# A change to a kernel

A Trainium2 kernel in Tile. Each change is traced through the code before it is run; then its result is given, and at the end why.

## The inputs

From the reference program:

~~~python
D_MODEL = 1024
BATCH = 1
SEQ = 512
DEPTH = 1
GRID_W = 64
CTX_LEN = 256
D_MIX = D_MODEL
RET_HEADS = 4
RET_WIDTH = D_MIX // 2
RET_DK = RET_WIDTH // RET_HEADS
RET_DV = RET_WIDTH // RET_HEADS
GLA_HEADS = 4
GLA_WIDTH = D_MIX - RET_WIDTH
GLA_DV = GLA_WIDTH // GLA_HEADS
GLA_DK = GLA_DV // 2
GLA_RANK = 16
GLA_GATE_NORM = 16.0
CHUNK = 64
ROPE_BASE = 10000.0
N_KEYS = 128
N_EXPERTS = N_KEYS * N_KEYS
PEER_HEADS = 8
PEER_TOPK = 16
PEER_DQ = 256
PEER_BLOCK = 128
N_MOD = 6
EPS = 1e-6
IN_SIZES = (RET_WIDTH, RET_WIDTH, RET_WIDTH, RET_WIDTH,
            GLA_HEADS * GLA_DK, GLA_HEADS * GLA_DK, GLA_WIDTH, GLA_WIDTH,
            GLA_RANK, GLA_RANK)
IN_COLS = sum(IN_SIZES)
kernel_name = "hymba_retention_gla_peer_dit"
F32 = jnp.float32
_drawn_inputs = setup_inputs
def setup_inputs(seed: int = 0) -> dict:
    key = jax.random.key(seed)
    ks = jax.random.split(key, 24)
    def nrm(k, shape, s):
        return jax.random.normal(k, shape, F32) * s
    base_logit = jnp.asarray(np.log(2.0 ** (5 + np.arange(RET_HEADS)) - 1.0), F32)[None, :]
    return {
        "x": nrm(ks[0], (BATCH, SEQ, D_MODEL), 1.0),
        "c": nrm(ks[1], (BATCH, D_MODEL), 1.0),
        "ctx": nrm(ks[2], (BATCH, CTX_LEN, D_MODEL), 1.0),
        "c_ctx": nrm(ks[3], (D_MODEL,), 1.0),
        "w_mod": nrm(ks[4], (DEPTH, D_MODEL, N_MOD * D_MODEL), 0.5 * D_MODEL ** -0.5),
        "b_mod": nrm(ks[5], (DEPTH, N_MOD * D_MODEL), 0.02),
        "norm1_w": 1.0 + nrm(ks[6], (DEPTH, D_MODEL), 0.02),
        "norm2_w": 1.0 + nrm(ks[7], (DEPTH, D_MODEL), 0.02),
        "w_in": nrm(ks[8], (DEPTH, D_MODEL, IN_COLS), D_MODEL ** -0.5),
        "ret_decay_f": base_logit + nrm(ks[9], (DEPTH, RET_HEADS), 0.05),
        "ret_decay_b": base_logit + nrm(ks[10], (DEPTH, RET_HEADS), 0.05),
        "gla_gk_up_f": nrm(ks[11], (DEPTH, GLA_RANK, GLA_HEADS * GLA_DK), GLA_RANK ** -0.5),
        "gla_gk_bias_f": nrm(ks[12], (DEPTH, GLA_HEADS * GLA_DK), 0.1),
        "gla_gk_up_b": nrm(ks[13], (DEPTH, GLA_RANK, GLA_HEADS * GLA_DK), GLA_RANK ** -0.5),
        "gla_gk_bias_b": nrm(ks[14], (DEPTH, GLA_HEADS * GLA_DK), 0.1),
        "w_out": nrm(ks[15], (DEPTH, D_MIX, D_MODEL), D_MIX ** -0.5),
        "peer_w_q": nrm(ks[16], (DEPTH, D_MODEL, PEER_HEADS * PEER_DQ), D_MODEL ** -0.5),
        "peer_k1": nrm(ks[17], (DEPTH, PEER_HEADS, N_KEYS, PEER_DQ // 2), (PEER_DQ // 2) ** -0.5),
        "peer_k2": nrm(ks[18], (DEPTH, PEER_HEADS, N_KEYS, PEER_DQ // 2), (PEER_DQ // 2) ** -0.5),
        "peer_down": nrm(ks[19], (DEPTH, N_EXPERTS, D_MODEL), D_MODEL ** -0.5),
        "peer_up": nrm(ks[20], (DEPTH, N_EXPERTS, D_MODEL), 0.5),
        "norm_f_w": 1.0 + nrm(ks[21], (D_MODEL,), 0.02),
    }
def setup_inputs(seed=0):
    import zlib
    import numpy as np
    out = dict(_drawn_inputs(seed))
    spreads = {}
    factors = {'norm1_w': 5.008,
     'norm2_w': 4.359,
     'gla_gk_bias_f': 7.261,
     'gla_gk_up_b': 2.714,
     'gla_gk_bias_b': 7.12,
     'norm_f_w': 2.741}
    for name, (base, spread) in spreads.items():
        noise = np.random.default_rng([zlib.crc32(name.encode()), seed]).standard_normal(out[name].shape)
        drawn = base * np.exp(spread * noise) if base else spread * noise
        out[name] = __import__('jax').numpy.asarray(drawn.astype(out[name].dtype))
    for name, factor in factors.items():
        out[name] = (out[name] * factor).astype(out[name].dtype)
    return out
~~~

## The kernel

This version passes the check below. Parts that the changes do not touch are left out, as marked.

~~~python
from contextlib import ExitStack
import numpy as np
import concourse.bass as bass
import concourse.tile as tile
from concourse import mybir
from concourse.masks import make_identity
F32 = mybir.dt.float32
F32R = mybir.dt.float32r
F16 = mybir.dt.float16
I32 = mybir.dt.int32
U32 = mybir.dt.uint32
AF = mybir.ActivationFunctionType
ALU = mybir.AluOpType
AX = mybir.AxisListType
P = 128
D = 1024
KT = 8
L = 512
LC = 256
H = 8
NEG = -3.0e38
EPS = 1e-6
GS = 1024.0
NB = 128
ROWS = ((0, 1, 16, 0), (1, 1, 8, 16), (2, 2, 5, 24), (4, 4, 3, 34), (8, 8, 1, 46))
NCAND = 54
ROWS8 = ((0, 1, 8, 0, 0, 0), (1, 1, 4, 8, 16, 0), (2, 2, 2, 12, 24, 5), (4, 4, 1, 16, 34, 3))
NC8 = 20
TB = 16
PG = P
NT = L - PG
NS = H * 16
TG = 32
AHEAD = (3, 4, 4, 4, 4, 4, 4, 4, 4, 4, 4, 4, 4, 4, 4, 4)
NTURN, NLEFT = 8, 12
DOTS_H, DOTS_G = 8, 40
def body(nc, tc, a, out, dbg=None):
    V, S, G, T, Y = nc.vector, nc.scalar, nc.gpsimd, nc.tensor, nc.sync
    MUL, ADD, SUB = ALU.mult, ALU.add, ALU.subtract
    es = ExitStack()
    def pool(name, bufs=1, **kw):
        return tc.tile_pool(name=name, bufs=bufs, **kw)
    def open_pool(name, bufs=1, **kw):
        return es.enter_context(pool(name, bufs, **kw))
# ... lines 45 to 47 left out
    psum = front.enter_context(pool("psf", space=bass.MemoryType.PSUM))
    banks = {"px": 4, "pc": 2, "ps": 2}
    def ps(name, tag="ps"):
        return psum.tile([P, 512], F32, tag=tag, name=name, bufs=banks[tag])
    def show(name, ap):
        if dbg is not None and name in dbg:
            Y.dma_start(dbg[name], ap)
    def mm3(o, ah, al, bh, bl, start, stop):
        T.matmul(o, ah, bh, start=start, stop=False)
        T.matmul(o, ah, bl, start=False, stop=False)
        T.matmul(o, al, bh, start=False, stop=stop)
    def split(hi, lo, src):
        S.activation(hi, src, AF.Copy)
        V.tensor_tensor(lo, src, hi.bitcast(F32), SUB)
    ident = cst.tile([P, P], F32, name="ident")
    make_identity(nc, ident)
    ones = cst.tile([P, P], F32, name="ones")
    V.memset(ones, 1.0)
    onesd = cst.tile([P, 1], F32, name="onesd")
    V.memset(onesd, 1.0 / D)
    onesh = cst.tile([P, 1], F32, name="onesh")
    V.memset(onesh, 1.0 / P)
    epsc = cst.tile([P, 1], F32, name="epsc")
    V.memset(epsc, EPS)
    onec = cst.tile([P, 1], F32, name="onec")
    V.memset(onec, 1.0)
    bmod = cst.tile([P, 48], F32, name="bmod")
    norms = cst.tile([P, 3, KT], F32, name="norms")
    modx = cst.tile([P, 48], F32, name="modx")
    modc = cst.tile([P, 16], F32, name="modc")
    a1x = cst.tile([P, KT], F32, name="a1x")
    a1c = cst.tile([P, KT], F32, name="a1c")
    a2x = cst.tile([P, KT], F32, name="a2x")
    g2s = cst.tile([P, KT], F32, name="g2s")
    g2d = drp.tile([KT, P], F32, name="g2d")
    fe = front.enter_context(pool("fe"))
    wk = front.enter_context(pool("wk", 2))
    early = ExitStack()
    ea = early.enter_context(pool("ea"))
    eps = ExitStack()
    def tmp_tile(name, n=L):
        return wk.tile([P, n], F32, tag="t", name=name, bufs=4)
    ctxT = ea.tile([P, KT, LC], F32, name="ctxT")
    xs = fe.tile([P, KT, L], F32, tag="og", name="xs")
    sx = fe.tile([P, D], F32, name="sx")
    scol = ea.tile([P, KT, 32], F32, name="scol")
    G.memset(scol, 0.0)
    ccol = ea.tile([P, KT, 2], F32, name="ccol")
    Y.dma_start(ccol, a["c_col"])
    Y.dma_start(bmod, a["bmodT"])
    Y.dma_start(norms, a["norms"])
    S.activation(scol[:, :, 0:2], ccol, AF.Silu)
    for k in range(0, KT, 2):
        Y.dma_start(xs[:, k:k + 2], a["xT"][:, k:k + 2])
    Y.dma_start(ctxT, a["ctxT"])
    wmas = []
    def wma_load():
        wmas.append(ea.tile([P, KT, 256], F32, name="wma", bufs=5))
        Y.dma_start(wmas[-1], a["wmoda"][len(wmas) - 1])
    wr0 = []
    def win0_load():
        wr0.append(wk.tile([P, 2, 512], F32, tag="wr", name="wr", bufs=3))
        Y.dma_start(wr0[-1], a["win"][0, len(wr0) - 1])
    wlr = wk.tile([P, KT, P], F32, tag="wr", name="wlr", bufs=3)
    wma_load()
    Y.dma_start(wlr, a["wlr"])
    win0_load()
    for i in range(3):
        wma_load()
    win0_load()
    def mod_later(j):
        wm = wk.tile([P, D], F32, tag="wr", name="wm", bufs=3)
        Y.dma_start(wm, a["wmodT"][j])
        V.scalar_tensor_tensor(wm, wm, 1.0, sx, MUL, MUL, accum_out=modx[:, j:j + 1])
    later = list(range(16, 48))
    def mods_step(n):
        for _ in range(n):
            if later:
                mod_later(later.pop(0))
    hxh = fe.tile([P, KT, L], F32R, name="hxh")
    hxl = fe.tile([P, KT, L], F32R, name="hxl")
    hch = fe.tile([P, KT, LC], F32R, tag="hch", name="hch")
    hcl = fe.tile([P, KT, LC], F32R, tag="hcl", name="hcl")
    def sumsq(acc, src, sq, first):
        if first:
            S.activation(acc, src, AF.Square)
        else:
            S.activation(sq, src, AF.Square)
            V.tensor_add(acc, acc, sq)
    def meansq(pt, terms):
        nc_ = terms[0].shape[-1] // P
        for i, sq in enumerate(terms):
            for c in range(nc_):
                T.matmul(pt[:, c:c + 1], sq[:, c * P:(c + 1) * P], onesd, start=(i == 0 and c == 0),
                         stop=(i == len(terms) - 1 and c == nc_ - 1))
    def sqrt_ahead(after):
        S.activation(cst.tile([P, 1], F32, tag="ahead", name="ahead"), after, AF.Sqrt, scale=0.0, bias=epsc)
    def inverse_rms(r, pt):
        S.activation(r, pt[:, :r.shape[-1]], AF.Sqrt, bias=epsc)
        V.reciprocal(r, r)
    def spread(pb, r, dg):
        nc_ = r.shape[-1]
        V.tensor_tensor(dg.rearrange("p (c j) -> p c j", j=P), ident[:, None, :].to_broadcast([P, nc_, P]),
                        r[:, :, None].to_broadcast([P, nc_, P]), MUL)
        T.matmul(pb[:, :nc_ * P], ones, dg, start=True, stop=True)
    def rstd(dst, pt, pb, dg, name):
        n = dst.shape[-1]
        r = cst.tile([P, n // P], F32, name=name)
        inverse_rms(r, pt)
        spread(pb, r, dg)
        S.activation(dst, pb[:, :n], AF.Copy)
        return dst
    sqrt_ahead(scol[:, 0, 0:1])
    sel = ea.tile([P, 2], F32, name="sel")
    V.tensor_reduce(sel, ident.rearrange("p (j c) -> p c j", j=4)[:, 0:2], AX.X, ADD)
    pmx = ps("pmx", "pc")
    def mod_first(k):
        for i in range(KT):
            j = 32 * (i % 4)
            T.matmul(pmx[j:j + 32, :256], scol[:, i], wmas[k][:, i], start=(i < 4), stop=(i >= 4))
        rma = ea.tile([P, 256], F32, name="rma", bufs=2)
        S.activation(rma, pmx[:, :256], AF.Copy)
        for c in range(2):
            T.matmul(pmx[:, 256 + 2 * c:258 + 2 * c], rma[:, c * P:(c + 1) * P], sel, start=True, stop=True)
        pm = pmx[:, 256:260].rearrange("p (s r) -> p s r", r=2)
        for r, m, o in ((1, modc, a1c), (0, modx, a1x)):
            V.tensor_tensor(m[:, k:k + 9:8], pm[:, :, r], bmod[:, k:k + 9:8], ADD)
            V.scalar_tensor_tensor(o[:, k:k + 1], m[:, 8 + k:9 + k], 1.0, norms[:, 0, k:k + 1], ADD, MUL)
    rsd = {}
    def rms_first(name, src, n):
        s2 = src.rearrange("p (a b) t -> p a (b t)", b=L // n)
        acc = ea.tile([P, L], F32, name="acc" + name)
        for k in range(KT * n // L):
            sumsq(acc, s2[:, k], k and tmp_tile("sq"), k == 0)
        pt = ps("ms")
        meansq(pt, [acc[:, i:i + n] for i in range(0, L, n)])
        rsd[name] = rstd(ea.tile([P, n], F32, name="rs" + name), pt, ps("rb", "px"), tmp_tile("dg", n), "r1" + name)
    rms_first("x", xs, L)
    mod_first(0)
    rms_first("c", ctxT, LC)
    def wpiece(src):
        wr = wk.tile([P, 2, 512], F32, tag="wr", name="wr", bufs=3)
        Y.dma_start(wr, src)
        return halves(wr)
    def halves(wr):
        wh = wk.tile([P, 2, 512], F32R, name="wh")
        wl = wk.tile([P, 2, 512], F32R, name="wl")
        split(wh, wl, wr)
        return wh, wl
    def group_start(ctx_cols):
        return [ps(f"px{i}", "px") for i in range(4)], [ps(f"pc{i}", "pc") for i in range(2)] if ctx_cols else None
    def group_piece(g, kp, px, pc, transposed, ctx_cols):
        wh, wl = wpiece(a["win"][g, kp])
        for kk in range(2):
            k = 2 * kp + kk
            st, sp = k == 0, k == KT - 1
            for i in range(4):
                s = slice(i * P, (i + 1) * P)
                if transposed:
                    mm3(px[i], wh[:, kk, s], wl[:, kk, s], hxh[:, k], hxl[:, k], st, sp)
                else:
                    mm3(px[i], hxh[:, k, s], hxl[:, k, s], wh[:, kk], wl[:, kk], st, sp)
            if ctx_cols:
                cs = slice(*ctx_cols)
                n = ctx_cols[1] - ctx_cols[0]
                for i in range(2):
                    s = slice(i * P, (i + 1) * P)
                    mm3(pc[i][:, :n], hch[:, k, s], hcl[:, k, s], wh[:, kk, cs], wl[:, kk, cs], st, sp)
    def group(g, transposed, ctx_cols=None):
        px, pc = group_start(ctx_cols)
        for kp in range(4):
            group_piece(g, kp, px, pc, transposed, ctx_cols)
            mods_step(2)
        return px, pc
    wlh = ea.tile([P, KT, P], F32R, name="wlh")
    wll = ea.tile([P, KT, P], F32R, name="wll")
    split(wlh, wll, wlr)
    plx, plc = ps("plx"), ps("plc")
    px = [ps(f"px{i}", "px") for i in range(4)]
    pc2 = ps("pc", "pc")
    pc = [pc2[:, :256], pc2[:, 256:]]
    whl = halves(wr0[0])
    for k in range(KT):
        kk = k % 2
        wh, wl = whl
        for src, n, a1, md, rs, hh, hl in ((ctxT, LC, a1c, modc, rsd["c"], hch, hcl), (xs, L, a1x, modx, rsd["x"], hxh, hxl)):
            tmp = tmp_tile("tmp")
            V.scalar_tensor_tensor(tmp[:, :n], src[:, k], a1[:, k:k + 1], rs[:, :n], MUL, MUL)
            S.activation(hh[:, k], tmp[:, :n], AF.Identity, bias=md[:, k:k + 1])
            V.scalar_tensor_tensor(hl[:, k], tmp[:, :n], md[:, k:k + 1], hh[:, k].bitcast(F32), ADD, SUB)
        if k + 4 < KT:
            wma_load()
        if k % 2 and k + 3 < KT:
            win0_load()
        if k + 1 < KT:
            mod_first(k + 1)
        mm3(plc[:, :LC], wlh[:, k], wll[:, k], hch[:, k], hcl[:, k], k == 0, k == KT - 1)
        mm3(plx, wlh[:, k], wll[:, k], hxh[:, k], hxl[:, k], k == 0, k == KT - 1)
        for i in range(4):
            s = slice(i * P, (i + 1) * P)
            mm3(px[i], wh[:, kk, s], wl[:, kk, s], hxh[:, k], hxl[:, k], k == 0, k == KT - 1)
        if k % 2 and k + 1 < KT:
            whl = halves(wr0[(k + 1) // 2])
        for i in range(2):
            s = slice(i * P, (i + 1) * P)
            mm3(pc[i], hch[:, k, s], hcl[:, k, s], wh[:, kk, 256:], wl[:, kk, 256:], k == 0 and i == 0, k == KT - 1 and i == 1)
    Y.dma_start(sx, a["c_row"].partition_broadcast(P))
    S.activation(sx, sx, AF.Silu)
    early.close()
    mixs = ExitStack()
    mx = mixs.enter_context(pool("mx"))
    lrT = mx.tile([64, L + LC], F32, tag="lr", name="lrT")
    V.memset(lrT, 1.0)
    gkx = mx.tile([64, 512], F32, tag="rope", name="gkx")
    Y.dma_start(gkx, a["gkx"])
    for r in (0, 32):
        S.activation(lrT[r:r + 16, L:], plc[r:r + 16, :LC], AF.Copy)
        S.activation(lrT[r:r + 16, :L], plx[r:r + 16], AF.Copy)
    gqk = mx.tile([P, 4, L], F32, tag="gqk", name="gqk")
    gqT, gkT = gqk[:, 0:2], gqk[:, 2:4]
    for i in range(2):
        S.activation(gqT[:, i], px[i], AF.Copy, scale=0.125)
        S.activation(gkT[:, i], px[2 + i], AF.Copy)
    kcu = mx.tile([P, 2, 256], F32, tag="qt", name="kcu")
    for i in range(2):
        S.activation(kcu[:, i], pc[i][:, :256], AF.Copy)
    lax = mx.tile([P, 4, 512], F32, tag="lax", name="lax")
    lac = mx.tile([P, 2, 512], F32, tag="lac", name="lac")
    gex = mx.tile([P, 4, 512], F32, tag="Sg", name="gex")
    gec = mx.tile([P, 2, 512], F32, tag="kt", name="gec")
    for i in (4, 5, 0, 1, 2, 3):
        ts = slice(i * P, (i + 1) * P)
        la, ge = (lax[:, i], gex[:, i]) if i < 4 else (lac[:, i - 4], gec[:, i - 4])
        pz = ps("pz")
        T.matmul(pz, lrT[:, ts], gkx, start=True, stop=True)
        V.tensor_single_scalar(la, pz, 0.0, ALU.min)
        V.scalar_tensor_tensor(ge, la, 2.0, pz, MUL, SUB)
        S.activation(ge, ge, AF.Exp)
    S.activation(gec, gec, AF.Ln, bias=onec)
    S.activation(gex, gex, AF.Ln, bias=onec)
    V.tensor_tensor(lac, lac, gec, SUB)
    for i in range(4):
        V.tensor_tensor(lax[:, i], lax[:, i], gex[:, i], SUB)
    tri = mx.tile([P, 5, P], F32, name="tri")
    Y.dma_start(tri, a["tri"])
    wctx = mx.tile([P, 2, 512], F32, tag="wctx", name="wctx")
    for i in range(2):
        pw = ps("pw")
        T.matmul(pw[:, :256], tri[:, 2], lac[:, i, :256], start=True, stop=(i == 1))
        if i == 0:
# ... lines 298 to 302 left out
    kcg = mx.tile([P, 2, 512], F32, tag="kc", name="kcg")
# ... lines 304 to 306 left out
    lg = mx.tile([P, 8], F32, name="lg")
    dec = mx.tile([P, 8], F32, name="dec")
    Y.dma_start(dec, a["decay"].partition_broadcast(P))
    ab = mx.tile([P, 8], F32, name="ab")
    u1 = mx.tile([P, 8], F32, name="u1")
    ln = mx.tile([P, 8], F32, name="ln")
    mz = mx.tile([P, 8], F32, name="mz")
    S.activation(ab, dec, AF.Abs)
    S.activation(ab, ab, AF.Exp, scale=-1.0)
# ... lines 316 to 318 left out
    V.tensor_single_scalar(mz, u1, 0.0, ALU.is_equal)
    V.tensor_tensor(u1, u1, mz, ADD)
    V.reciprocal(u1, u1)
    V.tensor_mul(ln, ln, u1)
    V.tensor_tensor(ln, ln, mz, ADD)
    V.tensor_mul(ln, ln, ab)
    V.scalar_tensor_tensor(lg, dec, 0.0, ln, ALU.min, SUB)
    pidx = mx.tile([P, 4], F32, name="pidx")
    Y.dma_start(pidx, a["pidx"])
    wret = mx.tile([P, 2, 2, 4], F32, name="wret")
# ... lines 329 to 333 left out
    gv = mx.tile([P, 4, 512], F32, tag="gv", name="gv")
    px, pc = group(1, False, (0, 512))
    for i in range(4):
        S.activation(gv[:, i], px[i], AF.Copy)
    vc = mx.tile([P, 2, 512], F32, tag="lac", name="vc")
    for i in range(2):
        S.activation(vc[:, i], pc[i], AF.Copy)
    S0 = mx.tile([P, 2, 2, P], F32, name="S0")
    for pr in range(2):
        vs = slice(pr * 256, (pr + 1) * 256)
        for d in range(2):
            fs = slice(d * 256 + pr * P, d * 256 + (pr + 1) * P)
            pst = ps("pst")
            for i in range(2):
                T.matmul(pst[:, :256], kcg[:, i, fs], vc[:, i, vs], start=(i == 0), stop=(i == 1))
            for e in range(2):
                es_ = slice(e * 64, (e + 1) * 64)
                S.activation(S0[es_, pr, d], pst[es_, e * P:(e + 1) * P], AF.Copy)
    og = fe.tile([P, 8, L], F32, tag="og", name="og")
    def head_norms(heads):
        pt = ps("pn")
        for i, h in enumerate(heads):
            sq = tmp_tile("sq")
            S.activation(sq, og[:, h], AF.Square)
            for c in range(4):
                T.matmul(pt[:, 4 * i + c:4 * i + c + 1], sq[:, c * P:(c + 1) * P], onesh, start=True, stop=True)
        r = cst.tile([P, 4 * len(heads)], F32, name=f"rh{heads[0]}")
        inverse_rms(r, pt)
        for i, h in enumerate(heads):
            pb = ps("pb")
            spread(pb, r[:, 4 * i:4 * i + 4], tmp_tile("dg"))
            V.tensor_mul(og[:, h], og[:, h], pb)
    for pr in range(2):
        Sg = mx.tile([P, 2, 8, P], F32, tag="Sg", name="Sg")
        qt = mx.tile([P, 2, L], F32, tag="qt", name="qt")
        kt = mx.tile([P, 2, L], F32, tag="kt", name="kt")
        EL = mx.tile([P, 2, 8], F32, name="EL")
        vs = slice(pr * 256, (pr + 1) * 256)
        def state(d, c):
            return S0[:, pr, d] if c == 7 * d else Sg[:, d, c]
        for d in range(2):
            fs = slice(d * 256 + pr * P, d * 256 + (pr + 1) * P)
            pg = ps("pg")
            for i in range(4):
                T.matmul(pg[:, i * P:(i + 1) * P], lax[:, i, fs], tri[:, d], start=True, stop=True)
            gs = tmp_tile("gs")
            S.activation(gs, pg, AF.Copy)
            ex = tmp_tile("ex")
            S.activation(ex, gs, AF.Exp)
            V.tensor_mul(qt[:, d], gqT[:, pr], ex)
            en = tmp_tile("en")
            S.activation(en, gs, AF.Exp, scale=-1.0)
            V.tensor_mul(kt[:, d], gkT[:, pr], en)
            g3 = gs.rearrange("p (c i) -> p c i", c=8)
            last = g3[:, :, 63:64] if d == 0 else g3[:, :, 0:1]
            S.activation(EL[:, d], last.rearrange("p c o -> p (c o)"), AF.Exp)
            df = tmp_tile("df")
            V.tensor_tensor(df.rearrange("p (c i) -> p c i", c=8), last.to_broadcast([P, 8, 64]), g3, SUB)
            S.activation(df, df, AF.Exp)
            V.tensor_mul(df, df, gkT[:, pr])
            ptr = ps("ptr")
            for i in range(4):
                T.transpose(ptr[:, i * P:(i + 1) * P], df[:, i * P:(i + 1) * P], ident)
            kn = wk.tile([P, 4, P], F32, name="kn")
            S.activation(kn, ptr.rearrange("p (i f) -> p i f", i=4), AF.Copy)
            us = wk.tile([P, 8, P], F32, tag="m4", name="us")
            for b in range(2):
                pus = [ps("pu") for e in range(2)]
                for x in range(2):
                    for e in range(2):
                        es_ = slice(e * 64, (e + 1) * 64)
                        T.matmul(pus[e][:, x * 256:(x + 1) * 256], kn[es_, 2 * b + x], gv[es_, 2 * b + x, vs], start=True, stop=True)
                us4 = us[:, 4 * b:4 * b + 4].rearrange("p (x e) f -> p x e f", x=2)
                for e in range(2):
                    pu4 = pus[e].rearrange("p (x e f) -> p x e f", x=2, e=2)
                    for h in range(2):
                        hs = slice(h * 64, (h + 1) * 64)
                        S.activation(us4[hs, :, e], pu4[hs, :, h], AF.Copy)
            for c in (range(7) if d == 0 else range(7, 0, -1)):
                n = c + 1 if d == 0 else c - 1
                V.scalar_tensor_tensor(Sg[:, d, n], state(d, c), EL[:, d, c:c + 1], us[:, c], MUL, ADD)
        both = [(e, 2 * pr + e, slice(e * 64, (e + 1) * 64)) for e in range(2)]
        pm = [[], []]
        for d in range(2):
            pscs = [ps("psc") for _ in both]
            for b in range(4):
                bs = slice(b * P, (b + 1) * P)
                for e, h, hs in both:
                    T.matmul(pscs[e][:, bs], kt[hs, d, bs], qt[hs, d, bs], start=True, stop=True)
            for e, h, hs in both:
                t1 = tmp_tile("pm").rearrange("p (b i) -> p b i", b=4)
                V.scalar_tensor_tensor(t1, pscs[e].rearrange("p (b i) -> p b i", b=4), 16.0,
                                       tri[:, d:d + 1].to_broadcast([P, 4, P]), MUL, MUL)
                pm[e].append(t1)
        pos = []
        for e, h, hs in both:
            V.tensor_tensor(pm[e][0], pm[e][0], pm[e][1], ADD)
            pos.append(ps("po"))
            for b in range(4):
                T.matmul(pos[e][:, b * P:(b + 1) * P], gv[:, b, h * P:(h + 1) * P], pm[e][0][:, b], start=(b == 0), stop=False)
        for c in range(8):
            for d in range(2):
                for e, h, hs in both:
                    T.matmul(pos[e][:, c * 64:(c + 1) * 64], state(d, c)[hs], qt[hs, d, c * 64:(c + 1) * 64],
                             start=False, stop=(c == 7 and d == 1))
        for e, h, hs in both:
            S.activation(og[:, 4 + h], pos[e], AF.Copy)
        head_norms((4 + 2 * pr, 5 + 2 * pr))
    rkT = mx.tile([P, 4, L], F32, name="rkT")
    rv = mx.tile([P, 4, 512], F32, name="rv")
    rope = mx.tile([P, 2, L], F32, tag="rope", name="rope")
    Y.dma_start(rope, a["rope"])
    def roped(dst, src):
        for i in range(4):
            sw = wk.tile([P, L], F32, name="sw")
            V.tensor_mul(sw[0:64], src[i][64:128], rope[64:128, 1])
            V.tensor_mul(sw[64:128], src[i][0:64], rope[0:64, 1])
            V.tensor_mul(dst[:, i], src[i], rope[:, 0])
            G.tensor_tensor(dst[:, i], dst[:, i], sw, ADD)
    px, pc = group(2, True, (0, 512))
    roped(rkT, px)
    kcr = mx.tile([P, 2, 2, 512], F32, tag="kc", name="kcr")
    for i in range(2):
        for d in range(2):
            V.tensor_tensor(kcr[:, d, i].rearrange("p (h f) -> p h f", h=4), pc[i].rearrange("p (h f) -> p h f", h=4),
                            wret[:, d, i][:, :, None].to_broadcast([P, 4, P]), MUL)
    px, pc = group(3, False, (0, 512))
    for i in range(4):
        S.activation(rv[:, i], px[i], AF.Copy)
    vcr = mx.tile([P, 2, 512], F32, tag="lac", name="vcr")
    for i in range(2):
        S.activation(vcr[:, i], pc[i], AF.Copy)
    Sr = mx.tile([P, 2, 4, P], F32, tag="wctx", name="Sr")
    for d in range(2):
        pst = ps("pst")
        for h in range(4):
            for i in range(2):
                T.matmul(pst[:, h * P:(h + 1) * P], kcr[:, d, i, h * P:(h + 1) * P], vcr[:, i, h * P:(h + 1) * P],
                         start=(i == 0), stop=(i == 1))
        S.activation(Sr[:, d], pst.rearrange("p (h f) -> p h f", h=4), AF.Copy)
    px, pc = group(4, True)
    rqT = fe.tile([P, 4, L], F32, tag="hch", name="rqT")
    roped(rqT, px)
    rel = mx.tile([P, 896], F32, tag="lr", name="rel")
    nlg = mx.tile([P, 4], F32, name="nlg")
    V.tensor_scalar_mul(nlg, lg[:, 4:8], -1.0)
    Y.dma_start(rel, a["rel"])
    toes = [fe.tile([P, 2, 896], F32, tag="hcl", name="toea"), mx.tile([P, 2, 896], F32, tag="lax", name="toeb")]
    for h in range(4):
        toe = toes[h // 2][:, h % 2]
        V.tensor_scalar(toe, rel, 0.0, lg[:, h:h + 1], ALU.max, MUL)
        tb = wk.tile([P, 896], F32, tag="m4", name="tb")
        V.tensor_scalar(tb, rel, 0.0, nlg[:, h:h + 1], ALU.min, MUL)
        V.tensor_tensor(toe, toe, tb, ADD)
        S.activation(toe, toe, AF.Exp)
        V.scalar_tensor_tensor(toe[:, 384:512], ident, 1.0, toe[:, 384:512], ADD, MUL)
    tpos = mx.tile([P, 2, L], F32, tag="kc", name="tpos")
    Y.dma_start(tpos, a["tpos"].partition_broadcast(P))
    for h in range(4):
        qd = []
        for d in range(2):
            w = tmp_tile("qdec")
            S.activation(w, tpos[:, d], AF.Exp, scale=lg[:, 4 * d + h:4 * d + h + 1])
            V.tensor_mul(w, w, rqT[:, h])
            qd.append(w)
        po = ps("po")
        for d in range(2):
            T.matmul(po, Sr[:, d, h], qd[d], start=(d == 0), stop=False)
        for b in range(4):
            psc = ps("psc", "pc")
            T.matmul(psc, rkT[:, h, b * P:(b + 1) * P], rqT[:, h], start=True, stop=True)
            pt = tmp_tile("pt")
            V.scalar_tensor_tensor(pt, psc, P ** -0.5, toes[h // 2][:, h % 2, 384 - P * b:896 - P * b], MUL, MUL)
            T.matmul(po, rv[:, b, h * P:(h + 1) * P], pt, start=False, stop=(b == 3))
        S.activation(og[:, h], po, AF.Copy)
    gates = []
    for g, tag in ((5, "gqk"), (6, "gv")):
        gt = mx.tile([P, 4, L], F32, tag=tag, name="gate")
        px, _ = group(g, True)
        for i in range(4):
            S.activation(gt[:, i], px[i], AF.Silu)
        gates.append(gt)
        if g == 5:
            head_norms((0, 1, 2, 3))
    mods_step(32)
    V.tensor_add(modx[:, 16:], modx[:, 16:], bmod[:, 16:])
    V.scalar_tensor_tensor(a2x, modx[:, 32:40], 1.0, norms[:, 1], ADD, MUL)
    V.tensor_scalar_mul(g2s, modx[:, 40:48], 1.0 / GS)
    Y.dma_start(g2d.rearrange("k p -> p k"), g2s)
    y = {}
    for g, th, tl in ((0, "hch", "hcl"), (1, "hxh", "hxl")):
        yh = fe.tile([P, 4, L], F32R, tag=th, name="yh")
        yl = fe.tile([P, 4, L], F32R, tag=tl, name="yl")
# ... lines 527 to 536 left out
    x2d = drp.tile([L // P, P, D], F32, name="x2d")
    xT = x2p.tile([P, KT, L], F32, name="xT")
    Y.dma_start(xT, a["xT"])
    rs2 = x2p.tile([P, L], F32, name="rs2")
    sqs = []
    for dh in range(2):
        px = [ps(f"px{i}", "px" if dh else "pc" if i < 2 else "ps") for i in range(4)]
        for mps in ((2,), (3,), (0, 1)):
            ws = [(2 * mp + kk, kk, *w) for mp in mps for w in [wpiece(a["wout"][dh, mp])] for kk in range(2)]
            for i, (k, kk, wh, wl) in [(i, w) for i in range(4) for w in ws] if len(mps) > 1 else [(i, w) for w in ws for i in range(4)]:
                s = slice(i * P, (i + 1) * P)
                mm3(px[i], wh[:, kk, s], wl[:, kk, s], *y[k], k == 4, k == 3)
        for i in range(4):
            k = 4 * dh + i
            V.scalar_tensor_tensor(xT[:, k], px[i], modx[:, 16 + k:17 + k], xT[:, k], MUL, ADD)
            if k == KT - 1:
                sqs.append(tmp_tile("sq"))
                S.activation(sqs[-1], xT[:, k], AF.Square)
                continue
            if k % 4 == 0:
                sqs.append(wk.tile([P, L], F32, tag="sw", name="acc2"))
            sumsq(sqs[-1], xT[:, k], k % 4 and tmp_tile("sq"), k % 4 == 0)
    show("x2", xT)
    pt2 = ps("ms2")
    meansq(pt2, sqs)
    rstd(rs2, pt2, ps("rb"), tmp_tile("dg"), "r2")
    front.close()
    psa = open_pool("psa", space=bass.MemoryType.PSUM)
# ... lines 565 to 570 left out
    hh = ff.tile([P, KT, L], F32R, name="hh")
    hl = ff.tile([P, KT, L], F32R, name="hl")
    act = open_pool("act", 4)
    ad = drp.tile([NB - NLEFT, P, NT], F32, name="ad")
    tk = ExitStack()
    tp = tk.enter_context(pool("tp"))
    eall = tp.tile([P, 4, H, 16], F32, name="eall")
    gall = tp.tile([P, 4, H, 16], F32, name="gall")
# ... lines 579 to 581 left out
    hg = tq.tile([P, KT, PG], F32, tag="hg", name="hg")
    for k in range(KT):
        tmp = tw.tile([P, L], F32, tag="qT", name="tmp")
        V.scalar_tensor_tensor(tmp, xT[:, k], a2x[:, k:k + 1], rs2, MUL, MUL)
        S.activation(hh[:, k], tmp, AF.Identity, bias=modx[:, 24 + k:25 + k])
        V.scalar_tensor_tensor(hl[:, k], tmp, modx[:, 24 + k:25 + k], hh[:, k].bitcast(F32), ADD, SUB)
        S.activation(hg[:, k], tmp[:, NT:], AF.Identity, bias=modx[:, 24 + k:25 + k])
    hr = ga.tile([P, D], F32, name="hr")
    for i in range(2):
        pt = ps("phr", "b")
        for k in range(4):
            T.transpose(pt[:, k * P:(k + 1) * P], hg[:, 4 * i + k], ident)
        S.activation(hr[:, 512 * i:512 * i + 512], pt, AF.Copy)
    def product(acc, src, p, tag, n):
        r = p.tile([P, KT, P], F32, tag=tag + "r", name=tag + "r", bufs=2 + (tag == "d"))
        Y.dma_start(r, src)
        rh = p.tile([P, KT, P], F32R, tag=tag + "h", name=tag + "h", bufs=2)
        rl = p.tile([P, KT, P], F32R, tag=tag + "l", name=tag + "l", bufs=2 + (tag == "d"))
        S.activation(rh, r, AF.Copy)
        V.tensor_tensor(rl, r, rh.bitcast(F32), SUB)
        for k in range(KT):
            mm3(acc, rh[:, k], rl[:, k], hh[:, k, :n], hl[:, k, :n], k == 0, k == KT - 1)
            if k % 2:
                yield
    def act_steps(i, at=None):
        pa = psa.tile([P, 512], F32, name="pa", bufs=2)[:, :NT]
        yield from product(pa, a["downT"][i], fw, "d", NT)
        if at is not None:
            S.activation(at, pa, AF.Gelu)
            return
        at = act.tile([P, NT], F32, name="at")
        S.activation(at, pa, AF.Gelu)
        S.dma_start(ad[i], at)
    def act_block(i):
        for _ in act_steps(i):
            pass
    nxt = 0
    def ahead(n):
        nonlocal nxt
        for _ in range(min(n, NB - NLEFT - nxt)):
            act_block(nxt)
            nxt += 1
    rows_e = ga.tile([P, NS], U32, name="rows_e")
    ag = ga.tile([P, NS], F32, name="ag")
    wg = ga.tile([P, NS], F32, name="wg")
    og_ = ga.tile([P, D], F32, name="og_")
    def row(table, s):
        r = ga.tile([P, D], F32, tag="row", name="row", bufs=6)
        G.indirect_dma_start(r, None, table, bass.IndirectOffsetOnAxis(rows_e[:, s:s + 1], 0))
        return r
    def row_steps():
        for s_ in range(NS):
            r = row(a["down"], s_)
            tc.keep_in_program_order(V.scalar_tensor_tensor(r, r, 1.0, hr, MUL, MUL, accum_out=ag[:, s_:s_ + 1]))
            yield
        S.activation(ag, ag, AF.Gelu)
        V.tensor_mul(wg, ag, wg)
        for s_ in range(NS):
            r = row(a["up"].rearrange("n p d -> (n p) d"), s_)
            w1 = wg[:, s_:s_ + 1]
            if s_:
                tc.keep_in_program_order(V.scalar_tensor_tensor(og_, r, w1, og_, MUL, ADD))
            else:
                V.tensor_scalar_mul(og_, r, w1)
            yield
    rowwise = row_steps()
    def rows_step(n):
        for _ in range(n):
            next(rowwise, None)
    keys = tq.tile([P, 16, P], F32, name="keys")
    Y.dma_start(keys, a["keysT"])
    ic = tq.tile([P, NCAND + NC8], F16, name="ic")
# ... lines 654 to 658 left out
    def query(blk):
        pq = ps("pq", "b")
        for _ in product(pq, a["wq"][blk], tq, "q", L):
            pass
        qTs[blk] = tw.tile([P, L], F32, name="qT")
        S.activation(qTs[blk], pq, AF.Copy)
    ex = tq.tile([P, 4, H, 16], F32, name="ex")
    query(0)
    for h in range(H):
        vv = tw.tile([P, 2, 4, 16], F32, name="vv")
        vi = tw.tile([P, 2, 4, 16], U32, name="vi")
        for half in range(2):
# ... lines 671 to 673 left out
            qT = qTs[blk]
            psc = ps("pks", "b")
            for t in range(4):
                T.matmul(psc[:, t * P:(t + 1) * P], qT[:, t * P:(t + 1) * P], keys[:, blk], start=True, stop=True)
            sc_ = tw.tile([P, 4, P], F32, name="sc_")
            S.activation(sc_, psc.rearrange("p (t n) -> p t n", t=4), AF.Copy)
            for t in range(4):
# ... lines 681 to 684 left out
                s2 = tw.tile([P, P], F32, name="s2")
# ... lines 686 to 690 left out
        fi = tw.tile([P, 2, 4, 16], F32, name="fi")
        G.tensor_scalar_mul(fi[:, 0], vi[:, 0], 128.0)
        G.tensor_copy(fi[:, 1], vi[:, 1])
        cs = tw.tile([P, 4, NCAND], F32, name="cs")
        ce = tw.tile([P, 4, NCAND + NC8], F32, name="ce")
        for src, dst, rows in ((vv, cs, ROWS), (fi, ce, ROWS + tuple((r[0], r[1], r[2], NCAND + r[3]) for r in ROWS8))):
            for a0, na, nb, off in rows:
                o = dst[:, :, off:off + na * nb].rearrange("p t (x y) -> p t x y", x=na)
                G.tensor_tensor(o, src[:, 0, :, a0:a0 + na][:, :, :, None].to_broadcast([P, 4, na, nb]),
                                src[:, 1, :, 0:nb][:, :, None, :].to_broadcast([P, 4, na, nb]), ADD)
        tv = gall[:, :, h]
        ti = tw.tile([P, 4, 16], U32, name="ti")
        for t in range(4):
            s3 = tw.tile([P, NCAND], F32, name="s3")
# ... lines 705 to 708 left out
            V.max_index(ti[:, t, 8:16], tv[:, t, 8:16], s3)
        G.tensor_tensor(ex[:, :, h], tv, tv[:, :, 0:1].to_broadcast([P, 4, 16]), SUB)
        if h == H - 1:
            S.activation(ex, ex, AF.Exp)
        tf = tw.tile([P, 2, 32, 2], F16, name="tf")
# ... lines 714 to 716 left out
        for half, (c0, nc_) in enumerate(((NCAND, NC8), (0, NCAND))):
            ks = slice(8 * half, 8 * half + 8)
            eq = tw.tile([P, 32 * NCAND], F16, name="eq")[:, :32 * nc_]
            V.tensor_tensor(eq.rearrange("p (k c q) -> p k c q", k=32, q=2),
                            ic[:, c0:c0 + nc_].rearrange("p (c q) -> p c q", q=2)[:, None].to_broadcast([P, 32, nc_ // 2, 2]),
                            tf[:, half, :, None, :].to_broadcast([P, 32, nc_ // 2, 2]), ALU.is_equal)
            pe = tw.tile([P, 32 * NCAND], F32, name="pe")[:, :32 * nc_]
            V.tensor_tensor(pe.rearrange("p (t k c) -> p t k c", t=4, k=8), eq.rearrange("p (t k c) -> p t k c", t=4, k=8),
                            ce[:, :, c0:c0 + nc_][:, :, None, :].to_broadcast([P, 4, 8, nc_]), MUL)
            V.tensor_reduce(eall[:, :, h, ks], pe.rearrange("p (t k c) -> p t k c", t=4, k=8), AX.X, ADD)
        V.tensor_copy(rows_e[:, 16 * h:16 * h + 16], eall[:, 3, h])
        pt = ps("px2", "b")
        for k in range(4):
            T.transpose(pt[:, k * P:(k + 1) * P], xT[:, 4 * (h % 2) + k, (h // 2) * P:(h // 2) * P + P], ident)
        xr = tw.tile([P, 512], F32, name="xr")
        S.activation(xr, pt, AF.Copy)
        Y.dma_start(x2d[h // 2, :, 512 * (h % 2):512 * (h % 2) + 512], xr)
    zs = tq.tile([P, 4, H], F32, name="zs")
    V.tensor_reduce(zs, ex, AX.X, ADD)
    V.reciprocal(zs, zs)
    V.tensor_tensor(gall, ex, zs[:, :, :, None].to_broadcast([P, 4, H, 16]), MUL)
    V.tensor_scalar_mul(wg, gall[:, 3].rearrange("p h k -> p (h k)"), GS)
    show("eall", eall)
# ... lines 740 to 744 left out
    gd = drp.tile([NT // TG, P, P, TG], F32, name="gd")
    eT = gw.tile([P, NT], F32, tag="o2", name="eT")
    gT = gw.tile([P, NT], F32, tag="on", name="gT")
    ahead(NTURN)
    for src, dst in ((eall, eT), (gall, gT)):
        pt = ps("ptr", "b")[:, :NT]
        for t in range(NT // P):
            T.transpose(pt[:, t * P:(t + 1) * P], src[:, t].rearrange("p h k -> p (h k)"), ident)
        V.tensor_copy(dst, pt)
    ei = gw.tile([P, NT], I32, tag="ow", name="ei")
    V.tensor_copy(ei, eT)
    ej = gw.tile([P, 2, NT], I32, tag="stg", name="ej")
    V.tensor_single_scalar(ej[:, 0], ei, 7, ALU.arith_shift_right)
    V.tensor_single_scalar(ej[:, 1], ei, 127, ALU.bitwise_and)
    ih = gp.tile([P, 2, NT], F16, name="ih")
    V.tensor_copy(ih, ej)
    gh = gp.tile([P, 2, NT], F16, name="gh")
    V.tensor_scalar_mul(gh[:, 0], gT, GS)
    V.scalar_tensor_tensor(gh[:, 1], gT, GS, gh[:, 0], MUL, SUB)
    io = gp.tile([P, P], F16, name="io")
    G.iota(io, [[1, P]], base=0, channel_multiplier=0, allow_small_or_imprecise_dtypes=True)
    i2 = gp.tile([P, 2, NT, 2], F16, name="i2")
    V.tensor_copy(i2, ih[:, :, :, None].to_broadcast([P, 2, NT, 2]))
    g2 = gp.tile([P, 2, NT, 2], F16, name="g2")
    V.tensor_copy(g2, gh[:, :, :, None].to_broadcast([P, 2, NT, 2]))
    def rows(ap):
        return ap.rearrange("p t (n q) -> p t n q", q=2)
    def wide(ap):
        return ap[:, :, None].to_broadcast([P, TB, P // 2, 2])
    def gate_products(stg, tb, o2, ow):
        for g in range(0, TB, 8):
            pg = psum.tile([P, 8, P], F32, tag="g", name="pgd", bufs=2)
# ... lines 777 to 786 left out
    def one_hots(tb):
        ts = slice(tb * TB, tb * TB + TB)
        o2 = gw.tile([P, TB, P], F16, name="o2")
        on = gw.tile([P, TB, P], F16, name="on")
        ow = gw.tile([P, 2, TB, P], F16, name="ow")
# ... lines 792 to 800 left out
    def acts():
        nonlocal nxt
        while nxt < NB - NLEFT:
            nxt += 1
            yield from act_steps(nxt - 1)
# ... lines 806 to 810 left out
    for tb in range(NT // TB):
        if tb % (TG // TB) == 0:
            stg = gw.tile([P, P, TG], F32, name="stg")
# ... lines 814 to 828 left out
    g2r = st.tile([P, D], F32, name="g2r", bufs=1)
    nfr = st.tile([P, D], F32, name="nfr", bufs=1)
    order = [*range(NB - NLEFT, NB), *range(NB - NLEFT)]
    def pair_steps(j):
        nonlocal gt
        i = order[2 * j]
        if j % 2 == 0:
            gt = st.tile([P, NT // TG, 4, TG], F32, name="gt", bufs=3)
            Y.dma_start(gt, gd[:, :, i:i + 4, :].rearrange("g p n t -> p g n t"))
        at = st.tile([P, 2, NT], F32, name="ae", bufs=4)
# ... lines 839 to 841 left out
        for x in range(2):
            if x and j >= NLEFT // 2:
                ur, uh, ul = [fw.tile([P, KT, P], t, tag="d" + n, name="d" + n, bufs=b).rearrange("p k e -> p (k e)")
                              for n, t, b in (("r", F32, 3), ("h", F32R, 2), ("l", F32R, 3))]
            else:
                ur, uh, ul = [st.tile([P, D], t, name="u" + n, bufs=3) for n, t in (("r", F32), ("h", F32R), ("l", F32R))]
# ... lines 848 to 856 left out
        wh = st.tile([P, 2, NT], F32R, name="wwh")
        wl = st.tile([P, 2, NT], F32R, name="wwl")
# ... lines 859 to 862 left out
    po = [psum.tile([P, D], F32, tag="po", name="po2", bufs=NT // P) for _ in range(NT // P)]
# ... lines 864 to 867 left out
    ss = cst.tile([P, 4, 3], F32, name="ss")
    def finish(tt, src, halves):
        xo = st.tile([P, D], F32, name="xo", bufs=4)
        Y.dma_start(xo, x2d[tt])
        yo = st.tile([P, D], F32, tag="ur", name="yo", bufs=3)
# ... lines 873 to 881 left out
        S.activation(s1, s1, AF.Sqrt, scale=1.0 / D, bias=epsc)
# ... lines 883 to 893 left out
        us, wh, wl = ready.pop(j)
# ... lines 895 to 919 left out
    same = (i[:, None] // 64) == (i[None, :] // 64)
# ... lines 921 to 945 left out
    def tr(m):
        return m.reshape(KT, P, -1).transpose(1, 0, 2)
# ... lines 948 to 975 left out
def kernel(**inputs):
# ... lines 977 to 980 left out
    args = {
        k: nc.dram_tensor(f"in_{k}", v.shape, mybir.dt.from_np(v.dtype), kind="ExternalInput").ap()
        for k, v in arrays.items()
    }
    out = nc.dram_tensor("out_0", (L // P, P, D), F32, kind="ExternalOutput").ap()
# ... lines 986 to 991 left out
~~~

## The check

Each version is built for the chip and then run in the instruction-level simulator with its race detector on. The run must end, and the outputs must be finite and agree with the reference within bounds. A version can fail by a data race, a semaphore race, a deadlock, NaN or inf, wrong values, a read of memory that it has not written, or a refusal by the build. The simulator fills memory that was never written with NaN and refuses most reads of bytes that still belong to an earlier tile. Tile gives a tile its slot at its first write; tiles of one tag take their slots in the order in which the code first writes them, while other ready work may be reordered; a deadlock over slots is found when the kernel is built.

## Change 1, to the kernel above

~~~diff
--- before.py
+++ after.py
@@ -99,7 +99,6 @@
     S.activation(scol[:, :, 0:2], ccol, AF.Silu)
     for k in range(0, KT, 2):
         Y.dma_start(xs[:, k:k + 2], a["xT"][:, k:k + 2])
-    Y.dma_start(ctxT, a["ctxT"])
     wmas = []
     def wma_load():
         wmas.append(ea.tile([P, KT, 256], F32, name="wma", bufs=5))
@@ -112,6 +111,7 @@
     wma_load()
     Y.dma_start(wlr, a["wlr"])
     win0_load()
+    Y.dma_start(ctxT, a["ctxT"])
     for i in range(3):
         wma_load()
     win0_load()
@@ -174,17 +174,17 @@
             V.tensor_tensor(m[:, k:k + 9:8], pm[:, :, r], bmod[:, k:k + 9:8], ADD)
             V.scalar_tensor_tensor(o[:, k:k + 1], m[:, 8 + k:9 + k], 1.0, norms[:, 0, k:k + 1], ADD, MUL)
     rsd = {}
-    def rms_first(name, src, n):
+    def rms_first(name, src, n, pt=None, pb=None):
         s2 = src.rearrange("p (a b) t -> p a (b t)", b=L // n)
         acc = ea.tile([P, L], F32, name="acc" + name)
         for k in range(KT * n // L):
             sumsq(acc, s2[:, k], k and tmp_tile("sq"), k == 0)
-        pt = ps("ms")
+        if pt is None:
+            pt, pb = ps("ms"), ps("rb", "px")
         meansq(pt, [acc[:, i:i + n] for i in range(0, L, n)])
-        rsd[name] = rstd(ea.tile([P, n], F32, name="rs" + name), pt, ps("rb", "px"), tmp_tile("dg", n), "r1" + name)
+        rsd[name] = rstd(ea.tile([P, n], F32, name="rs" + name), pt, pb, tmp_tile("dg", n), "r1" + name)
     rms_first("x", xs, L)
     mod_first(0)
-    rms_first("c", ctxT, LC)
     def wpiece(src):
         wr = wk.tile([P, 2, 512], F32, tag="wr", name="wr", bufs=3)
         Y.dma_start(wr, src)
@@ -226,31 +226,38 @@
     px = [ps(f"px{i}", "px") for i in range(4)]
     pc2 = ps("pc", "pc")
     pc = [pc2[:, :256], pc2[:, 256:]]
-    whl = halves(wr0[0])
-    for k in range(KT):
-        kk = k % 2
-        wh, wl = whl
-        for src, n, a1, md, rs, hh, hl in ((ctxT, LC, a1c, modc, rsd["c"], hch, hcl), (xs, L, a1x, modx, rsd["x"], hxh, hxl)):
-            tmp = tmp_tile("tmp")
-            V.scalar_tensor_tensor(tmp[:, :n], src[:, k], a1[:, k:k + 1], rs[:, :n], MUL, MUL)
-            S.activation(hh[:, k], tmp[:, :n], AF.Identity, bias=md[:, k:k + 1])
-            V.scalar_tensor_tensor(hl[:, k], tmp[:, :n], md[:, k:k + 1], hh[:, k].bitcast(F32), ADD, SUB)
-        if k + 4 < KT:
-            wma_load()
-        if k % 2 and k + 3 < KT:
-            win0_load()
-        if k + 1 < KT:
-            mod_first(k + 1)
+    def hidden(k, src, n, a1, md, rs, hh, hl):
+        tmp = tmp_tile("tmp")
+        V.scalar_tensor_tensor(tmp[:, :n], src[:, k], a1[:, k:k + 1], rs[:, :n], MUL, MUL)
+        S.activation(hh[:, k], tmp[:, :n], AF.Identity, bias=md[:, k:k + 1])
+        V.scalar_tensor_tensor(hl[:, k], tmp[:, :n], md[:, k:k + 1], hh[:, k].bitcast(F32), ADD, SUB)
+    whs = [halves(wr0[0])]
+    for k in range(KT + 1):
+        if k < KT:
+            wh, wl = whs[k // 2]
+            hidden(k, xs, L, a1x, modx, rsd["x"], hxh, hxl)
+            if k + 4 < KT:
+                wma_load()
+            if k % 2 and k + 3 < KT:
+                win0_load()
+            mm3(plx, wlh[:, k], wll[:, k], hxh[:, k], hxl[:, k], k == 0, k == KT - 1)
+            for i in range(4):
+                s = slice(i * P, (i + 1) * P)
+                mm3(px[i], wh[:, k % 2, s], wl[:, k % 2, s], hxh[:, k], hxl[:, k], k == 0, k == KT - 1)
+            if k + 1 < KT:
+                mod_first(k + 1)
+        if k == 0:
+            rms_first("c", ctxT, LC, plc[:, LC:], pc2)
+            continue
+        k -= 1
+        wh, wl = whs[k // 2]
+        hidden(k, ctxT, LC, a1c, modc, rsd["c"], hch, hcl)
         mm3(plc[:, :LC], wlh[:, k], wll[:, k], hch[:, k], hcl[:, k], k == 0, k == KT - 1)
-        mm3(plx, wlh[:, k], wll[:, k], hxh[:, k], hxl[:, k], k == 0, k == KT - 1)
-        for i in range(4):
-            s = slice(i * P, (i + 1) * P)
-            mm3(px[i], wh[:, kk, s], wl[:, kk, s], hxh[:, k], hxl[:, k], k == 0, k == KT - 1)
-        if k % 2 and k + 1 < KT:
-            whl = halves(wr0[(k + 1) // 2])
         for i in range(2):
             s = slice(i * P, (i + 1) * P)
-            mm3(pc[i], hch[:, k, s], hcl[:, k, s], wh[:, kk, 256:], wl[:, kk, 256:], k == 0 and i == 0, k == KT - 1 and i == 1)
+            mm3(pc[i], hch[:, k, s], hcl[:, k, s], wh[:, k % 2, 256:], wl[:, k % 2, 256:], k == 0 and i == 0, k == KT - 1 and i == 1)
+        if k % 2 == 0 and k + 2 < KT:
+            whs.append(halves(wr0[k // 2 + 1]))
     Y.dma_start(sx, a["c_row"].partition_broadcast(P))
     S.activation(sx, sx, AF.Silu)
     early.close()
~~~

### Trace

1. Hunks in order.
   - The `ctxT` load moves on the sync queue from after `xs` to after `wlr` and `wr0[0]`, ahead of three `wma_load()` calls.
   - `rms_first` gains `pt` and `pb`. The early context call goes away.
   - The loop becomes `range(KT + 1)`. Trip k handles x slice k, then context slice k-1. Trip 0 runs `rms_first("c", ctxT, LC, plc[:, LC:], pc2)` inside two accumulator banks.
   - `whl` becomes the list `whs` (tags `wh`, `wl`, two slots each). `mod_first(k + 1)` moves behind the x matmuls.

2. Sync queue: does any load now wait on something behind it?
   - Four `wma` tiles are loaded before the loop, from five slots. The three `wr` slots take `wlr`, `wr0[0]` and `wr0[1]`. No load before the loop waits for a slot, and `ctxT` has its own slot in `ea`.
   - Trip 0 loads `wmas[4]`, the fifth slot. Trip 1 loads `wmas[5]`, which needs `wmas[0]` back; its reader is `mod_first(0)`, before the loop. Trip 3 loads `wmas[7]`, which needs `wmas[2]`, read by `mod_first(2)` in trip 1.
   - `win0_load()` runs when `k % 2 and k + 3 < KT`, at k=1 and k=3. `wr0[2]` takes `wlr`'s slot after `split(wlh, wll, wlr)`, and `wr0[3]` takes `wr0[0]`'s slot after `halves(wr0[0])`. Both releases come earlier in the code, so no cycle forms.

3. `ctxT` readers: does one come before the load? The readers are `sumsq` in trip 0 and `hidden(k, ctxT, ...)` from trip 1. The load precedes both in the code, under the same tile, so Tile's dependency orders them.

4. `whs` by hand.
   - Before the loop: `whs[0]`. Trip 0: x slice 0 reads `whs[0]`, then `continue`.
   - Trip 1: x slice 1 and context slice 0 read `whs[0]`. Then `k % 2 == 0 and k + 2 < KT` with k=0 appends `halves(wr0[1])`.
   - Trip 2: x slice 2 reads `whs[1]`; context slice 1 reads `whs[0]`, its last use.
   - Trip 3: x slice 3 and context slice 2 read `whs[1]`. `halves(wr0[2])` is appended into the slot that `whs[0]` has left. `wr0[2]` was loaded in trip 1.
   - Trip 4: x slice 4 reads `whs[2]`; context slice 3 is the last use of `whs[1]`. Trip 5 appends `halves(wr0[3])` into that slot; `wr0[3]` was loaded in trip 3.
   - Trips 6 and 7: x reads `whs[3]`. Context slice 5 in trip 6 reads `whs[2]`; slice 6 would append only if 8 < 8. Trip 8 has no x part, and context slice 7 reads `whs[3]`.
   Every index exists when read, and two slots suffice.

5. Modulation columns: are they ready? `hidden(k, xs, ...)` reads `a1x[:, k]` and `modx[:, k]`. `mod_first(0)` precedes the loop and `mod_first(k + 1)` closes the x part of trip k, so trip k+1 finds its columns. Context slice k comes one trip later still. The last call is `mod_first(7)` at k=6. `rsd["c"]` is first evaluated in trip 1, after trip 0 sets it, so there is no missing key.

6. PSUM slots.
   - Tag `ps` (2): x's `ms`, then `plx`, then `plc`. First writes come in that order: `mm3(plx, ...)` in trip 0, then `meansq` into `plc`. `ms` is released after `inverse_rms` for x, independent of the loop.
   - Tag `px` (4): `rb`, then four accumulators. The fourth waits for `rb`, whose reader is x's `S.activation(dst, pb[:, :n], AF.Copy)`, before the loop.
   - Tag `pc` (2): `pmx` and `pc2`.
   Fewer tiles pass through `ps` and `px` than before, and no slot waits on later work.

7. `plc` bank: can the mean-square columns and the accumulator spoil each other?
   - `n` is 256, so `acc` gives two terms and `nc_` is 2. The matmuls write columns 256 and 257, with `start` only on the first. The Trainium skill's PSUM page says that a starting matmul clears the written bits of the whole bank over the quadrants it writes, and leaves data alone. Column 257's first matmul therefore overwrites and the second term adds.
   - The bits at columns 0 to 255 are cleared too, but no partial sum is there yet: the first `mm3(plc[:, :LC], ...)` is in trip 1, with `k == 0`.
   - That start clears the bits of columns 256 and 257. Are they finished with? The matmul reads `hch[:, 0]`, made from `rs`, made from `r`, which is the result of reading `pt[:, :2]`. The data chain puts the read first, and nothing writes those columns again.
   - The final read is `plc[r:r + 16, :LC]`, clear of the scratch columns.

8. `pc2` bank. `spread` writes `pb[:, :256]` with start and stop, and `rstd` copies it to `rsc`. The first `mm3(pc[0], ...)` has `start` at `k == 0 and i == 0`, clearing the bank and overwriting columns 0 to 255. `pc[1]` has no start, finds its bits clear and overwrites columns 256 to 511. The old value was copied first, since `hch[:, 0]` needs `rsc`. Could ScalarE read the bank while TensorE writes it? The same chain orders them, and Tile tracks a same-bank pair of two engines within a tensor.

9. Tag `t`, four slots. The order is now x's squares and `dg`, `tmp` of x slice 0, three context squares, the context `dg`, `tmp` of x slice 1, and so on. The context `dg` is freed by the `spread` matmul, which needs `ones` and `dg` only; TensorE work ahead of it in the code needs x slice 0, `whs[0]` and `wmas[1]`, all produced earlier. No tile of this tag waits on a later one.

10. Operands: the squares, scalings, splits and matmuls keep their engines and dtypes. `plc[:, LC:]` is 256 fp32 columns starting at byte 1024 of the bank, aligned. `pt[:, :2]` and `pb[:, :256]` fit. Tile shapes in `ea`, `wk` and `cst` are unchanged, so a space sum is not needed.

11. Names and closing: `whl` has no printed use after the loop; `group_piece` and the `wout` loop set `kk` themselves. Assigning to `k` inside the loop does not alter the `range`. `early.close()` follows trip 8, after the last readers of `ctxT`, `wlh` and `rsc`. The omitted lines lie outside this region.

12. No fault stands. The riskiest access is the statistics scratch in the two accumulator banks. It is closed by the chain through `rsd["c"]` and `hch[:, 0]` into the starts at `k == 0` and `k == 0 and i == 0`. The forecast is that the build and the check go through.

Verdict before the run: it passes the check (chance of passing: 92 in 100).

### Result

The version passed the check. It also gave the right result on a Trainium2 chip.

## Why change 1 passed

A near version deadlocked:

~~~text
DeadlockException: Deadlock detected!
Tile rb_256 (needed by I-262, InstMatmult from kernel.py::152) is waiting for a slot of tag 'px' of pool 'psf' (bufs=4); all of that tag's slots are held by px0_193, px1_194, px2_195, px3_196.
Tile wh_422 (needed by I-424, InstActivation from kernel.py::60) is waiting for a slot of tag 'wh' (without tag= or offset=, a tile's tag is its name) of pool 'wk' (bufs=2); all of that tag's slots are held by wh_198, wh_316.
Tile wm_777 (needed by I-778, InstDMACopy from kernel.py::120) is waiting for a slot of tag 'wr' of pool 'wk' (bufs=3); all of that tag's slots are held by wr_270, wr_376, wr_735.
[cut]
~~~

From that version to this one:

~~~diff
--- before.py
+++ after.py
@@ -175,12 +175,13 @@
             V.scalar_tensor_tensor(o[:, k:k + 1], m[:, 8 + k:9 + k], 1.0, norms[:, 0, k:k + 1], ADD, MUL)
     rsd = {}
-    def rms_first(name, src, n):
+    def rms_first(name, src, n, pt=None, pb=None):
         s2 = src.rearrange("p (a b) t -> p a (b t)", b=L // n)
         acc = ea.tile([P, L], F32, name="acc" + name)
         for k in range(KT * n // L):
             sumsq(acc, s2[:, k], k and tmp_tile("sq"), k == 0)
-        pt = ps("ms")
+        if pt is None:
+            pt, pb = ps("ms"), ps("rb", "px")
         meansq(pt, [acc[:, i:i + n] for i in range(0, L, n)])
-        rsd[name] = rstd(ea.tile([P, n], F32, name="rs" + name), pt, ps("rb", "px"), tmp_tile("dg", n), "r1" + name)
+        rsd[name] = rstd(ea.tile([P, n], F32, name="rs" + name), pt, pb, tmp_tile("dg", n), "r1" + name)
     rms_first("x", xs, L)
     mod_first(0)
@@ -247,5 +248,5 @@
                 mod_first(k + 1)
         if k == 0:
-            rms_first("c", ctxT, LC)
+            rms_first("c", ctxT, LC, plc[:, LC:], pc2)
             continue
         k -= 1
~~~

The context statistics now run in trip 0, after `mm3(px[i], ...)` has given all four `px` slots to accumulators that are read only after the loop. A fifth `px` tile there would close a cycle, and `rms_first("c", ctxT, LC, plc[:, LC:], pc2)` asks for none. It borrows idle parts of two accumulator banks.

The near version called `rms_first("c", ctxT, LC)`, so `ps("rb", "px")` was a new tile. The message says that `rb_256`, needed by the matmul I-262, waits while px0_193 to px3_196 hold all four slots. Those are freed only after x slices 4 to 7, of which slices 4 and 5 need `whs[2]`. `wh_422` (likely `whs[2]`) waits because wh_198 and wh_316 (likely `whs[0]` and `whs[1]`) hold the two `wh` slots. `whs[0]` is read last by context slice 1, which needs `rsd["c"]` and so `rb`. The `wm_777` wait is likely downstream.

The slot rule comes from the message: a tile waits while its tag's slots are all held.

Sharing the banks is safe. By the Trainium skill's PSUM page, a starting matmul clears bits over the bank, not data. The starts at `k == 0` and `k == 0 and i == 0` come after the scratch reads through `hch[:, 0]`.

The trace in hindsight. The forecast was right. Step 6 decided it: only one `rb` passes through `px`, read before the loop, and the two scratch regions take no slot. Steps 7 and 8 closed the sharing. Step 6 did not trace the cycle that a second `rb` would make through `whs[2]` and `whs[0]`.

Step 9 is false where it says the spread matmul "needs `ones` and `dg` only": it also needs its output bank `pc2`. Its list "x slice 0, `whs[0]` and `wmas[1]`" leaves out `wlh`, `wll`, `sel` and the context `acc` that `meansq` reads. Its conclusion about tag `t` stands.

No verdict rested on left-out lines. The checker's pass settles the simulated order and bank sharing; the separate chip run gave the right result there.

To carry over. When a computation is moved to after long-lived accumulators have taken their PSUM slots, count the tiles of each tag it still asks for and check whether freeing an accumulator depends on that computation's result.
